# A change to a kernel

A Trainium2 kernel in Tile. Each change is traced through the code before it is run; then its result is given, and at the end why.

## The inputs

From the reference program:

~~~python
D_MODEL = 2048
BATCH = 1
SEQ = 1024
DEPTH = 1
DEC_BATCH = 1
DEC_SEQ = 256
PAST_LEN = 128
GRID_W = 64
NA_HEADS = 8
NA_HEAD_DIM = 128
NA_WIDTH = NA_HEADS * NA_HEAD_DIM
NA_WIN_ROWS = 8
NA_WIN_COLS = 16
ML_HEADS = 4
ML_HEAD_DIM = 256
ML_WIDTH = ML_HEADS * ML_HEAD_DIM
ML_CHUNK = 64
ML_CONV_W = 5
MIX_WIDTH = NA_WIDTH + ML_WIDTH
N_GATE_COLS = 2 * 2 * ML_HEADS
PROJ_COLS = 4 * NA_WIDTH + 5 * ML_WIDTH + N_GATE_COLS
RMS_EPS = 1e-6
kernel_name = 'hymba_na2d_mlstm_bidir_encoder'
_drawn_inputs = setup_inputs
def setup_inputs(seed: int = 0) -> dict:
    key = jax.random.key(seed)
    ks = jax.random.split(key, 12)
    nrm = jax.random.normal
    x_prompt = nrm(ks[0], (BATCH, SEQ, D_MODEL), jnp.float32)
    x_sample = nrm(ks[1], (DEC_BATCH, DEC_SEQ, D_MODEL), jnp.float32)
    ln_w = 1.0 + 0.02 * nrm(ks[2], (DEPTH, D_MODEL), jnp.float32)
    w_in = nrm(ks[3], (DEPTH, D_MODEL, PROJ_COLS), jnp.float32) * (D_MODEL ** -0.5)
    na_rpb = 0.1 * nrm(ks[4], (DEPTH, NA_HEADS, 2 * NA_WIN_ROWS - 1, 2 * NA_WIN_COLS - 1), jnp.float32)
    ml_conv_w = nrm(ks[5], (DEPTH, ML_CONV_W, 2 * ML_WIDTH), jnp.float32) * (ML_CONV_W ** -0.5)
    ml_conv_b = 0.02 * nrm(ks[6], (DEPTH, 2 * ML_WIDTH), jnp.float32)
    ig_b = 0.1 * nrm(ks[7], (DEPTH, 2, 1, ML_HEADS), jnp.float32)
    fg_b = jnp.linspace(3.0, 6.0, ML_HEADS, dtype=jnp.float32)[None, None, None, :] + 0.1 * nrm(ks[8], (DEPTH, 2, 1, ML_HEADS), jnp.float32)
    ml_gate_b = jnp.concatenate([ig_b, fg_b], axis=2)
    ml_norm_w = 1.0 + 0.02 * nrm(ks[9], (DEPTH, ML_WIDTH), jnp.float32)
    w_out = nrm(ks[10], (DEPTH, MIX_WIDTH, D_MODEL), jnp.float32) * (MIX_WIDTH ** -0.5)
    final_norm_w = 1.0 + 0.02 * nrm(ks[11], (D_MODEL,), jnp.float32)
    return {'x_prompt': x_prompt, 'x_sample': x_sample, 'ln_w': ln_w, 'w_in': w_in, 'na_rpb': na_rpb,
            'ml_conv_w': ml_conv_w, 'ml_conv_b': ml_conv_b, 'ml_gate_b': ml_gate_b, 'ml_norm_w': ml_norm_w,
            'w_out': w_out, 'final_norm_w': final_norm_w}
def setup_inputs(seed=0):
    import zlib
    import numpy as np
    out = dict(_drawn_inputs(seed))
    spreads = {}
    factors = {'ln_w': 6.038, 'na_rpb': 7.48, 'ml_conv_b': 8.0, 'ml_norm_w': 8.0, 'final_norm_w': 2.903}
    for name, (base, spread) in spreads.items():
        noise = np.random.default_rng([zlib.crc32(name.encode()), seed]).standard_normal(out[name].shape)
        drawn = base * np.exp(spread * noise) if base else spread * noise
        out[name] = __import__('jax').numpy.asarray(drawn.astype(out[name].dtype))
    for name, factor in factors.items():
        out[name] = (out[name] * factor).astype(out[name].dtype)
    return out
~~~

## The kernel

This version passes the check below. Parts that the changes do not touch are left out, as marked.

~~~python
from contextlib import ExitStack
import concourse.bass as bass
import concourse.tile as tile
from concourse import mybir
from concourse.masks import make_identity
from concourse._compat import with_exitstack
F32 = mybir.dt.float32
F32R = mybir.dt.float32r
AF = mybir.ActivationFunctionType
ALU = mybir.AluOpType
P = 128
D = 2048
KT = D // P
TS = 256
TP = 1024
TT = TS + TP
GA, GB = 768, 512
GSZ, GOF = (GA, GB), (0, GA)
NA_H, ML_H = 8, 4
EPS = 1e-6
NEG = -1.0e30
NCH = 56
HALF = GA // 2
NU = 8
VW, VP = 258, 272
NRA, NWS, NWT, NPC, NPO = 3, 8, 4, 5, 6
NAK = 384
KC0 = (0, 8, 24, 32)
BKIND = (0, 1, 1, 2)
BIAS_S = 6 * NAK
# ... lines 31 to 36 stand in the diff
    tc: tile.TileContext,
    xT: bass.AP,
    xtok: bass.AP,
    w_in: bass.AP,
    w_g: bass.AP,
    w_o: bass.AP,
    lnw: bass.AP,
    rpb_tab: bass.AP,
    conv_w: bass.AP,
    conv_b: bass.AP,
# ... lines 47 to 50 left out
):
    nc = tc.nc
    V, S, G, PE, DM = nc.vector, nc.scalar, nc.gpsimd, nc.tensor, nc.sync
    const = ctx.enter_context(tc.tile_pool(name="const", bufs=1))
    dram = ctx.enter_context(tc.tile_pool(name="spill", bufs=1, space=bass.MemoryType.DRAM))
    ps = ctx.enter_context(tc.tile_pool(name="ps", bufs=3, space=bass.MemoryType.PSUM))
    def f(ap):
        return ap.bitcast(F32)
    def bank(tag, name):
        return ps.tile([P, 512], F32, tag=tag, name=name, bufs=3 if tag == "pr" else 5)
    pT = [dram.tile([P, TT], F32, tag=f"pT{n}", name=f"pT{n}") for n in range(NCH)]
    vD = [dram.tile([TT, 256], F32, tag=f"vD{u}", name=f"vD{u}") for u in range(NU)]
    mixT = [dram.tile([P, TT], F32, tag=f"mx{k}", name=f"mx{k}") for k in range(KT)]
    aD = {
        s: dram.tile([ML_H, T // 256, 2, 256], F32, tag=f"aD{s}", name=f"aD{s}")
        for s, T in (("s", TS), ("p", TP))
# ... lines 67 to 72 stand in the diff
    G.memset(ones, 1.0)
    def tri(t, cm, base, fill_true):
        G.memset(t, fill_true[0])
        G.affine_select(
            out=t, in_=t, pattern=[[-cm, P]], base=base, channel_multiplier=cm,
            compare_op=ALU.is_ge, fill=fill_true[1],
        )
        return t
    mhalf = const.tile([P, 16], F32, tag="mhalf", name="mhalf")
    G.memset(mhalf, -0.5)
    lnw_sb = const.tile([P, KT], F32, tag="lnw", name="lnw_sb")
    DM.dma_start(lnw_sb, lnw)
# ... lines 85 to 87 left out
    def rsqrt_mean(out, ssum, n, count):
        G.tensor_scalar(out, ssum, 1.0 / count, EPS, op0=ALU.mult, op1=ALU.add)
        G.tensor_tensor(out, out, mhalf[:, :n], op=ALU.pow)
    def x_raw(pool, shape, tag, bufs, g, k):
        raw = pool.tile([P, shape], F32, tag=tag, name=f"xr{g}_{k}", bufs=bufs)[:, : GSZ[g]]
        DM.dma_start(raw, xT[:, k, GOF[g] : GOF[g] + GSZ[g]])
        return raw
    def x_square(g, i):
        t, q = divmod(i, 2)
        r0 = GOF[g] + t * P
        raw = wa.tile([P, 1024], F32, tag="ra", name=f"xq{g}_{i}", bufs=NRA)
        DM.dma_start(raw, xtok[r0 : r0 + P, q * 1024 : (q + 1) * 1024])
        S.activation(raw, raw, AF.Square, accum_out=ssq[g][:, t, q : q + 1])
    def x_rstd(g):
        n = GSZ[g] // P
        rc = rcs[g][:, :n]
        V.tensor_reduce(rc, ssq[g][:, :n], axis=mybir.AxisListType.X, op=ALU.add)
        rsqrt_mean(rc, rc, n, float(D))
    def x_stats(g, dgs):
        rc, rb = rcs[g], rbs[g]
        n = GSZ[g] // P // 2
        for c in range(2):
            b = bank("a", f"rsps{g}_{c}")
            dg = dgs(c)
            for t in range(n):
                ts_ = slice(t * P, (t + 1) * P)
                V.tensor_scalar(
                    dg[:, ts_], ident, rc[:, c * n + t : c * n + t + 1], None, op0=ALU.mult
                )
            PE.matmul(b[:, : n * P], ones, dg[:, : n * P], start=True, stop=True)
            V.tensor_copy(rb[:, c * n * P : (c + 1) * n * P], b[:, : n * P])
# ... lines 119 to 128 left out
    def split(hi, lo, src, scale=None):
        if scale is None:
            S.copy(hi, src)
            V.tensor_tensor(lo, src, f(hi), op=ALU.subtract)
        else:
            S.mul(hi, src, scale)
            V.scalar_tensor_tensor(lo, src, scale, f(hi), op0=ALU.mult, op1=ALU.subtract)
    def split_a(hi, lo, src):
        S.copy(hi, src)
        V.tensor_tensor(lo, src, f(hi), op=ALU.subtract)
    def out_scaled(o, src, rb, n):
        if n < KT0:
            V.scalar_tensor_tensor(o, src, float(P) ** -0.5, rb, op0=ALU.mult, op1=ALU.mult)
        else:
            V.tensor_tensor(o, src, rb, op=ALU.mult)
    r_ctx, a_ctx = ExitStack(), ExitStack()
    xr = r_ctx.enter_context(tc.tile_pool(name="xr", bufs=1, side="right"))
    xa = a_ctx.enter_context(tc.tile_pool(name="xa", bufs=1))
    wa = a_ctx.enter_context(tc.tile_pool(name="wa", bufs=2))
    xb11, xg = {}, {}
    for kk in range(8):
        xpool = xr if kk < 4 else xa
        xb11[kk] = xpool.tile([P, 2, HALF], F32R, tag=f"xb{kk}", name=f"xb{kk}")
        for g_ in range(3):
            xg[g_, kk] = xpool.tile([P, 2, 2, HALF], F32R, tag=f"xg{g_}_{kk}", name=f"xg{g_}_{kk}")
    rbs = [xa.tile([P, GA], F32, tag="rstdb0", name="rstdb0"), None]
    XSLOT = {2: (0, 0), 3: (0, 1), 6: (1, 0), 5: (1, 1), 4: (2, 0), 7: (2, 1)}
    def xop(i, kk, b_):
        if i == 1:
            return xb11[kk][:, b_]
        g_, c = XSLOT[i]
# ... lines 160 to 167 left out
    def first_tiles():
        names = ("pr", "pr", "pr", "a", "a", "a", "a", "a")
        pb = [bank(t, f"fb{j}")[:, :HALF] for j, t in enumerate(names)]
        raw = {}
        def ops(g_, kk):
            if (g_, kk) not in xg:
                xg[g_, kk] = xa.tile([P, 2, 2, HALF], F32R, tag=f"xg{g_}_{kk}", name=f"xg{g_}_{kk}")
# ... lines 175 to 190 left out
        def scale(kk, h):
# ... lines 192 to 195 left out
        def sums(kk):
# ... lines 197 to 204 left out
        for kk in range(8):
# ... lines 206 to 239 left out
            xs = {
# ... lines 241 to 254 left out
        Cn = [pc(f"fo{n}") for n in range(4)]
# ... lines 256 to 262 left out
        for kk in range(8 - LAG, 8):
# ... lines 264 to 278 left out
    def conv_taps(dst, src, ct, n, pad):
        S.activation(
            dst[:, :n], src[:, 2 - pad : 2 - pad + n], AF.Identity,
            bias=cb_sb[:, ct : ct + 1], scale=cw_sb[:, ct, 2:3],
        )
        for j in (0, 1, 3, 4):
            a = max(pad - j, 0)
            V.scalar_tensor_tensor(
                dst[:, a:n], src[:, a + j - pad : n + j - pad], cw_sb[:, ct, j : j + 1],
                dst[:, a:n], op0=ALU.mult, op1=ALU.add,
            )
            yield
        S.activation(src[:, :n], dst[:, :n], AF.Tanh, scale=0.5)
        V.scalar_tensor_tensor(
            dst[:, :n], src[:, :n], 1.0, dst[:, :n], op0=ALU.add, op1=ALU.mult
        )
    def finish_a(n1, Cn):
        nm = f"A{n1}"
        for j in range(2):
            if n1 >= NCH:
                break
            if QK0 <= n1 < OT0:
                ct = n1 - QK0 + j
                DM.dma_start(qb[ct], Cn[j][:, GA - 4 :])
                cv = pc(f"{nm}cv{j}")
                yield from conv_taps(cv, Cn[j], ct, GA - 2, 2)
                DM.dma_start(cD[ct][:, : GA - 2], cv[:, : GA - 2])
            else:
                if OT0 <= n1 < ZT0:
                    S.activation(Cn[j], Cn[j], AF.Tanh, scale=0.5)
                elif n1 >= GT0:
                    th = pc(f"{nm}th{j}")
# ... lines 311 to 325 left out
    def pair_a(n1, bg=iter(()), hook=None):
        nm = f"A{n1}"
        tags = ("pr", "pr", "pr", "a", "a", "a", "a")
        order = (1, 5, 6, 4, 7, 2, 3)
        bk = {i: bank(t, f"{nm}b{i}")[:, :HALF] for i, t in zip(order, tags)}
        Cn, C = [], []
        def scaled(q):
            out_scaled(C[q], C[q], rbs[0][:, (q % 2) * HALF : (q % 2 + 1) * HALF], n1)
        def plus(q, src, i):
            V.tensor_tensor(C[q], C[src], bk[i], op=ALU.add)
        def fold(i):
            if i == 1:
                S.copy(C[0], bk[1])
            elif i == 6:
                plus(1, 0, 6)
            elif i == 7:
# ... lines 342 to 347 left out
            elif i == 2:
                plus(0, 0, 2)
                scaled(0)
            elif i == 3:
                plus(1, 1, 3)
                scaled(1)
        for r in range(4):
            if r == 2 and hook is not None:
                hook()
            if r == 3:
                Cn += [pc(f"{nm}c{j}") for j in range(2)]
                C += [Cn[q // 2][:, (q % 2) * HALF : (q % 2 + 1) * HALF] for q in range(4)]
            raw = wa.tile([P, 1024], F32, tag="ra", name=f"{nm}r{r}", bufs=NRA)
            DM.dma_start(raw, w_in[n1 // 2, r])
            A = {(j, f_): raw[:, (2 * j + f_) * 256 :][:, :256] for j in range(2) for f_ in range(2)}
            def summed(i, x, y_, op):
                t = wa.tile([P, 256], F32, tag="wt", name=f"{nm}t{r}{i}", bufs=NWT)
                G.tensor_tensor(t, x, y_, op=op)
                return t
            src = {1: A[0, 0], 4: A[1, 1], 2: A[0, 1]}
            for i in order:
                if i == 5:
                    src[5] = summed(5, A[1, 0], A[1, 1], ALU.add)
                elif i == 6:
                    src[6] = summed(6, src[5], A[0, 0], ALU.subtract)
                elif i == 7:
# ... lines 374 to 379 stand in the diff
                    kk = 2 * r + q
                    mm_c(
                        bk[i], lambda a_: t[:, a_, q * P : (q + 1) * P],
                        lambda b_: xop(i, kk, b_), kk == 0, kk == 7,
                    )
                if r == 3:
                    fold(i)
                elif i in (5, 4, 2):
                    next(bg, None)
        for _ in bg:
            pass
        return finish_a(n1, Cn)
    def gates_a():
        raw = wa.tile([P, 1024], F32, tag="ra", name="gAw", bufs=NRA)
# ... lines 394 to 396 left out
        V.tensor_tensor(ext[0], ab[0], ab[1], op=ALU.add)
        V.tensor_scalar(ext[1], ab[0], -1.0, None, op0=ALU.mult)
        st = []
        for i, src in enumerate((*ab, *ext)):
            t = wsa(f"gAt{i}").rearrange("p h c -> p (h c)")[:, : 8 * 32 + 96]
            G.memset(f(t), 0.0)
# ... lines 403 to 406 left out
        sel = raw[0:32, 512:528]
        V.tensor_tensor(sel, ident[0:32, 0:16], ident[0:32, 16:32], op=ALU.add)
        gs = pc("gAg")
        for th, prods in enumerate((((0, 1), (1, 2)), ((2, 3), (3, 7)))):
            b = bank("a", f"gAb{th}")[:, :HALF]
            n = 0
            for w_, i in prods:
                for kk in range(8):
                    for hl_ in range(2):
                        PE.matmul(
                            b, st[w_][:, kk * 32 : kk * 32 + P], xop(i, kk, hl_),
# ... lines 418 to 420 left out
            V.tensor_copy(gs[0:32, th * HALF : (th + 1) * HALF], b[0:32])
        for tt in range(GA // P):
            b = bank("a", f"gAt{tt}")
            PE.matmul(b[:, :16], gs[0:32, tt * P : (tt + 1) * P], sel, start=True, stop=True)
# ... lines 425 to 435 left out
    w4_sb = const.tile([P, 8], F32, tag="w4", name="w4_sb")
    DM.dma_start(w4_sb, mlnw)
    V.tensor_scalar(w4_sb, w4_sb, 0.25, None, op0=ALU.mult)
    order = [4, 6]
    rest = list(range(KT0, QK0, 2)) + list(range(OT0, NCH, 2))
    for i in range(NU):
        order += [QK0 + 2 * i, NCH + 2 * i, *rest[2 * i : 2 * i + 2]]
    pools = []
    def second_pools():
        r_ctx.close()
        for name, bufs in (("wb", 2), ("xp0", 1)):
            pools.append(ctx.enter_context(tc.tile_pool(name=name, bufs=bufs, side="right")))
    bg = opening
    for i, n1 in enumerate(order):
        bg = pair_a(n1, bg, second_pools if i == len(order) - 1 else None)
# ... lines 451 to 457 left out
    for _ in bg:
        pass
    a_ctx.close()
    wb, xp0 = pools
    late = ctx.enter_context(tc.tile_pool(name="late", bufs=1))
    mask_f, mask_b = (
        tri(late.tile([P, P], F32, tag=n, name=n), cm, 0, (0.0, NEG))
        for n, cm in (("mask_f", -1), ("mask_b", 1))
    )
    xp1 = ctx.enter_context(tc.tile_pool(name="xp1", bufs=1))
    def po(name):
        return wb.tile([P, 520], F32, tag="po", name=name, bufs=NPO)
    def w_piece(src, name):
        raw = wb.tile([P, 1024], F32, tag="wraw", name=f"wr_{name}", bufs=2)
        dst = raw
        if len(src.shape) == 3:
            dst = raw.rearrange("p (j c) -> p j c", j=2)
        DM.dma_start(dst, src)
        return raw
    def w_split(raw, lo_, hi_, name):
        n = hi_ - lo_
# ... lines 479 to 484 stand in the diff
        for r in range(4):
            raw = w_piece(w_in[n1 // 2, r], f"{n1}_{r}")
            t = [w_split(raw, j * 512, j * 512 + 512, f"{n1}_{r}{j}") for j in range(2)]
            for f_ in range(2):
                for q in range(2):
                    xs = X.get(8 * f_ + 2 * r + q)
                    c = (2 * f_ + q) * P
                    first, last = r + f_ + q == 0, r == 3 and f_ == 1 and q == 1
                    for j, passes in enumerate((FORTH, FORTH[::-1])):
                        for m, (wi, xi) in enumerate(passes):
                            PE.matmul(
                                pb[j], t[j][:, wi, c : c + P], xs[xi],
                                start=first and m == 0, stop=last and m == 2,
                            )
        out = []
        for j in range(2):
            o = po(f"pco{n1}_{j}")
            if QK0 <= n1 < OT0:
                ct = n1 - QK0 + j
                DM.dma_start(o[:, 0:4], qb[ct])
                for z in (260, 518):
                    G.memset(o[:, z : z + 2], 0.0)
                out_scaled(
                    o[:, 4:].rearrange("p (s c) -> p s c", s=2)[:, :, :256],
# ... lines 509 to 519 stand in the diff
            if not late:
# ... lines 521 to 544 stand in the diff
        w = 272 if gates else 256
        nt = GB // P
        if gates:
            outs = [bank("a", f"pv{u}_{i}")[:, :w] for i in range(nt)]
        else:
            pb = [bank("pr", f"pv{u}_{i}") for i in range(nt // 2)]
            outs = [pb[t // 2][:, (t % 2) * 256 : (t % 2) * 256 + 256] for t in range(nt)]
        for r in range(4):
            raw = w_piece(w_in[NCH // 2 + u, r], f"v{u}_{r}")
            rawv = raw.rearrange("p (j f q c) -> p f q j c", j=2, f=2, q=2)
            if gates:
                graw = wb.tile([P, 2, 2, 16], F32, tag="wgr", name=f"wg{r}", bufs=2)
# ... lines 557 to 559 left out
            for f_ in range(2):
                t = wb.tile([P, 2, 544], F32R, tag="wsp", name=f"wsv_{u}_{r}_{f_}", bufs=4)
# ... lines 562 to 565 left out
                split(h2, l2, rawv[:, f_])
                if gates:
                    split(t4[:, 0, :, 256:272], t4[:, 1, :, 256:272], graw[:, f_])
                for tt in range(nt):
                    for q in range(2):
                        first, last = r + f_ + q == 0, r == 3 and f_ == 1 and q == 1
                        xh, xl = X.get(8 * f_ + 2 * r + q)
                        for m, (xs, wi) in enumerate(((xh, 0), (xh, 1), (xl, 0))):
                            PE.matmul(
                                outs[tt],
                                xs[:, tt * P : (tt + 1) * P],
                                t[:, wi, q * w : (q + 1) * w],
                                start=first and m == 0 and (gates or tt % 2 == 0),
                                stop=last and m == 2 and (gates or tt % 2 == 1),
                            )
        rc = rcs[1]
        for tt in range(nt):
            o = wb.tile([P, 256], F32, tag="vo", name=f"vo{u}_{tt}", bufs=2)
            S.mul(o, outs[tt][:, :256], rc[:, tt : tt + 1])
            r0 = GA + tt * P
            DM.dma_start(vD[u][r0 : r0 + P, :], o)
            if gates:
                V.scalar_tensor_tensor(
# ... lines 589 to 596 stand in the diff
        return ap.tile([P, 512], dt, tag="mid", name=name, bufs=6)[:, :n]
    def sml(name, n=256, dt=F32):
        return ap.tile([P, 260], dt, tag="sml", name=name, bufs=6)[:, :n]
    def na_tile(tag, shape, name, bufs, dt=F32):
        return ap.tile(shape, dt, tag=tag, name=name, bufs=bufs)
    def na_softmax(nm, qs, ks, nkeys, h, boff):
        b = bank("a", f"{nm}s")
        for i, (a_, b_) in enumerate(((0, 0), (0, 1), (1, 0))):
            PE.matmul(b[:, :nkeys], qs(a_), ks(b_), start=i == 0, stop=i == 2)
# ... lines 606 to 612 left out
        S.activation(st, st, AF.Exp, bias=sm[:, 0:1], scale=-1.0, accum_out=sm[:, 2:3])
        V.reciprocal(sm[:, 3:4], sm[:, 2:3])
        S.mul(st, st, sm[:, 3:4])
        return st
    def na_transpose(nm, st, order, dst):
        b = bank("a", f"{nm}t")
        n = len(order)
        for i, c in enumerate(order):
            PE.transpose(b[:, i * P : (i + 1) * P], st[:, c * P : (c + 1) * P], ident)
        bv = b[:, : n * P].rearrange("p (k q) -> p k q", q=P)
        S.copy(dst[0], bv)
        V.tensor_tensor(dst[1], bv, f(dst[0]), op=ALU.subtract)
    def na_sample(h):
        nm = f"nas{h}"
        qk = na_tile("nqk", [P, 4, TP], f"{nm}qk", 1, F32R)[:, :, :TS]
        for i, src in enumerate((pT[QT0 + h], pT[KT0 + h])):
            raw = na_tile("nraw", [P, 512], f"{nm}r{i}", 2)[:, :TS]
            DM.dma_start(raw, src[:, TP:])
            split(qk[:, 2 * i], qk[:, 2 * i + 1], raw)
        yield
        v = na_tile("nv", [P, 2, 512], f"{nm}v", 2, F32R)
        raw = na_tile("nraw", [P, 512], f"{nm}rv", 2)[:, :TS]
        DM.dma_start(
            raw.rearrange("p (t c) -> p t c", c=P),
            vD[h // 2][TP:, (h % 2) * P : (h % 2 + 1) * P].rearrange("(t p) c -> p t c", p=P),
        )
        split(v[:, 0, :TS], v[:, 1, :TS], raw)
        st = [
            na_softmax(
                f"{nm}_{t}", lambda a_: qk[:, a_, t * P : (t + 1) * P],
                lambda b_: qk[:, 2 + b_, :], TS, h, BIAS_S + t * TS,
# ... lines 644 to 646 left out
        yield
        pt = na_tile("npt", [P, 2, 768], f"{nm}pt", 1, F32R)
        for t in range(2):
            na_transpose(
                f"{nm}_{t}", st[t], (0, 1),
# ... lines 652 to 655 left out
            )
        yield
        b = bank("a", f"{nm}o")
        for c in range(2):
            for i, (a_, b_) in enumerate(((0, 0), (0, 1), (1, 0))):
                PE.matmul(
                    b[:, :TS], v[:, a_, c * P : (c + 1) * P], pt[:, b_, c * TS : (c + 1) * TS],
# ... lines 663 to 669 stand in the diff
        nm = f"nap{h}"
        hd = {}
        def setup():
            t = na_tile("nqk", [P, 4, TP], f"{nm}qk", 1, F32R)
            q, k = ([t[:, 2 * i + z] for z in range(2)] for i in range(2))
            for half in range(2):
                cs = slice(half * 512, half * 512 + 512)
                for w_, t, src in (("q", q, pT[QT0 + h]), ("k", k, pT[KT0 + h])):
                    raw = na_tile("nraw", [P, 512], f"{nm}{w_}r{half}", 2)
                    DM.dma_start(raw, src[:, cs])
                    if w_ == "q":
                        d = [
                            x_[:, cs].rearrange("p (b r c) -> p r b c", b=4, c=16) for x_ in t
                        ]
                        split(*d, raw.rearrange("p (r b c) -> p r b c", b=4, c=16))
# ... lines 685 to 691 stand in the diff
            q, k = hd["q"], hd["k"]
            n2 = f"{nm}_{c4}"
            kc = KC0[c4]
            kv = [x_.rearrange("p (r c) -> p r c", c=64) for x_ in k]
            v = na_tile("nv", [P, 2, 512], f"{n2}v", 2, F32R)
            raw = na_tile("nraw", [P, 512], f"{n2}vr", 2)
            vs = vD[h // 2][:TP, (h % 2) * P : (h % 2 + 1) * P].rearrange("(r c) d -> r c d", c=64)
            for m in range(4):
                DM.dma_start(raw[:, m * P : (m + 1) * P], vs[4 * m : 4 * m + 4, kc : kc + 32, :])
            st = [
                na_softmax(
                    f"{n2}_{rh}",
# ... lines 704 to 709 left out
            yield
            split(v[:, 0], v[:, 1], raw)
            pt = na_tile("npt", [P, 2, 768], f"{n2}pt", 1, F32R)
            for rh in range(2):
                na_transpose(
                    f"{n2}_{rh}", st[rh], ((1, 2, 0), (0, 1, 2))[rh],
# ... lines 716 to 720 left out
            yield
            b = bank("a", f"{n2}o")
            b2 = b.rearrange("p (z c) -> p z c", z=2)
            ends = ((0, 0), (P, 3))
            for o, m in ends:
                PE.matmul(
                    b2[:, :, o : o + P], v[:, 0, m * P : (m + 1) * P],
                    pt[:, :, 512 + o : 512 + o + P], start=m == 0, stop=False,
                    skip_group_check=True,
                )
            osum = na_tile("nst", [P, NAK], f"{n2}os", 3)[:, :256]
            S.copy(osum, b[:, 256:])
            for j, m in enumerate((1, 2)):
                for a_, b_ in ((0, 0), (0, 1), (1, 0)):
                    PE.matmul(
                        b[:, :256], v[:, a_, m * P : (m + 1) * P],
                        pt[:, b_, j * 256 : (j + 1) * 256], start=False, stop=False,
                        skip_group_check=True,
                    )
            for o, m in ends:
                PE.matmul(
                    b[:, o : o + P], v[:, 1, m * P : (m + 1) * P],
                    pt[:, 0, 512 + o : 512 + o + P], start=False, stop=m == 3,
                    skip_group_check=True,
                )
            V.tensor_tensor(osum, osum, b[:, :256], op=ALU.add)
# ... lines 747 to 757 stand in the diff
        yield setup()
# ... lines 759 to 765 stand in the diff
        ]
    def ml_gates(sq, tris):
        nt, t0 = (2, 8) if sq == "s" else (8, 0)
        T = nt * P
        nm = f"mg{sq}"
# ... lines 771 to 779 stand in the diff
        )
        mL = e
        V.scalar_tensor_tensor(e, fg, -1.0, fg, op0=ALU.mult, op1=ALU.max)
        S.activation(e, e, AF.Exp, scale=-1.0)
        S.activation(e, e, AF.Ln, bias=1.0)
        V.tensor_scalar(lf, fg, 0.0, None, op0=ALU.min)
        V.tensor_tensor(lf, lf, e, op=ALU.subtract)
        b = bank("a", f"{nm}tri")
        n8 = nt * 8
        lf2 = lf.rearrange("p t c -> p (t c)")
        for i, m in enumerate((*tris, ones)):
            PE.matmul(b[:, i * n8 : (i + 1) * n8], m, lf2, start=True, stop=True)
        bv = b[:, : 5 * n8].rearrange("p (i t c) -> p i t c", i=5, c=8)
        V.tensor_copy(PL[:, :, 0:4], bv[:, 0, :, 0:4])
        V.tensor_copy(PL[:, :, 4:8], bv[:, 1, :, 4:8])
        V.tensor_copy(EX[:, :, 0:4], bv[:, 2, :, 0:4])
        V.tensor_copy(EX[:, :, 4:8], bv[:, 3, :, 4:8])
        V.tensor_copy(tot, bv[:, 4])
# ... lines 798 to 804 stand in the diff
                b = bank("a", f"{nm}{w_}{c}")
                cn = min(4, nt - c)
                for t in range(cn):
                    PE.transpose(b[0:8, t * P : (t + 1) * P], src[:, c + t, :], ident)
                V.tensor_copy(r[:, c * P : (c + cn) * P], b[0:8, : cn * P])
            rows.append(r[:, :T])
        b = bank("a", f"{nm}mc")
        for d in range(2):
            mr = rma[d][:, :T]
# ... lines 814 to 819 left out
            for t in range(nt):
                PE.transpose(
# ... lines 822 to 827 left out
        S.activation(em, mc, AF.Exp, scale=-1.0)
        V.tensor_tensor(a1, PL, mc, op=ALU.subtract)
        r = rfi[0]
        for c in range(0, nt, 4):
            b = bank("a", f"{nm}a{c}")
            cn = min(4, nt - c)
            for t in range(cn):
                PE.transpose(b[0:8, t * P : (t + 1) * P], a1[:, c + t, :], ident)
            V.tensor_copy(r[:, c * P : (c + cn) * P], b[0:8, : cn * P])
        for d in range(2):
            DM.dma_start(
                aD[sq][:, :, d, :], r[d * 4 : d * 4 + 4, :T].rearrange("h (j c) -> h j c", c=256)
            )
        if nt == 2:
# ... lines 842 to 852 stand in the diff
                compare_op=ALU.is_ge, fill=0.0,
            )
            PE.matmul(b[:, i * n8 : (i + 1) * n8], sel, mc2, start=True, stop=True)
            V.tensor_copy(dst, b[:, i * n8 : (i + 1) * n8].rearrange("p (t c) -> p t c", c=8))
        V.tensor_copy(ei, a1)
        V.tensor_copy(w, bo)
        G.memset(so, 0.0)
        def add(dst, x, y_, op=ALU.add):
            V.tensor_tensor(dst, x, y_, op=op)
        nc_ = nt // 2
        for J in range(nc_):
# ... lines 864 to 868 left out
            for t in (t0_, t1_):
# ... lines 870 to 873 left out
                add(w[:, t, F], w[:, t, F], mL[:, t1_, F], ALU.subtract)
                add(w[:, t, B], w[:, t, B], mF[:, t0_, B], ALU.subtract)
            if 0 < J < nc_ - 1:
                add(so[:, J, :], tot[:, t0_, :], tot[:, t1_, :])
                add(so[:, J, F], so[:, J, F], mL[:, t0_ - 1, F])
                add(so[:, J, F], so[:, J, F], mL[:, t1_, F], ALU.subtract)
                add(so[:, J, B], so[:, J, B], mF[:, t1_ + 1, B])
                add(so[:, J, B], so[:, J, B], mF[:, t0_, B], ALU.subtract)
        for t in (ei, w, so):
            S.activation(t, t, AF.Exp)
        V.tensor_scalar(w, w, 0.5 / 16.0, None, op0=ALU.mult)
        return em, bd, bo, ei, w, so
    def ml_units(sq, h, gates):
        T, off = (TS, TP) if sq == "s" else (TP, 0)
        nc_ = T // 256
        nm = f"ml{sq}{h}"
        em, bd, bo, ei, w, so = gates
        def load_c(name, base, J):
            cv = mid(f"{name}cv", 512).rearrange("p (a c) -> p a c", a=2)
            c0 = off + J * 256
            for dt in range(2):
                DM.dma_start(cv[:, dt, :], cD[base + dt][:, c0 : c0 + 256])
            return cv
# ... lines 897 to 918 left out
        def state_unit(J):
            n1 = f"{nm}a{J}"
            cv = load_c(n1, 8 + 2 * h, J)
# ... lines 922 to 933 left out
            for d in range(2):
# ... lines 935 to 940 left out
                for st in range(2):
                    src, sc = tb[:, st * 256 : (st + 1) * 256], w[:, 2 * J + st, hc : hc + 1]
# ... lines 943 to 963 left out
        def out_unit(J):
            n2 = f"{nm}_{J}"
            c0 = off + J * 256
# ... lines 967 to 983 left out
            for st in range(2):
# ... lines 985 to 991 left out
                for d in range(2):
# ... lines 993 to 1001 left out
                    if st == d:
                        os_ = slice((1 - st) * P, (2 - st) * P)
# ... lines 1004 to 1023 left out
            for d in range(2):
                hc = d * 4 + h
                inter = J != (0, nc_ - 1)[d]
                for e in range(2):
                    if inter:
                        C = Cf if d == 0 else Cr
# ... lines 1030 to 1036 left out
                        S.mul(x, b[:, :VW], ei[:, 2 * J + e, hc : hc + 1])
                    b = bank("a", f"{n2}acc{d}{e}")
# ... lines 1039 to 1049 left out
            hs = mid(f"{n2}hs", 512).rearrange("p (h c) -> p h c", h=2)
            r = ap.tile([P, 8], F32, tag="smr", name=f"{n2}r", bufs=4)
            for e in range(2):
                for d in range(2):
# ... lines 1054 to 1059 left out
                    V.scalar_tensor_tensor(
                        r[:, c : c + 1], acc[d, e][:, 256:257], -1.0, r[:, c : c + 1],
                        op0=ALU.mult, op1=ALU.max,
                    )
                    V.reciprocal(r[:, c : c + 1], r[:, c : c + 1])
                S.mul(hs[:, e, :], acc[0, e][:, :256], r[:, e * 2 : e * 2 + 1])
                V.scalar_tensor_tensor(
                    hs[:, e, :], acc[1, e][:, :256], r[:, e * 2 + 1 : e * 2 + 2], hs[:, e, :],
                    op0=ALU.mult, op1=ALU.add,
                )
                jk = sml(f"{n2}jk{e}")
                S.activation(jk, hs[:, e, :], AF.Square, accum_out=r[:, 4 + e : 5 + e])
            rsqrt_mean(r[:, 6:8], r[:, 4:6], 2, 256.0)
            yield
            tp = bank("a", f"{n2}tp")
            for e in range(2):
                V.tensor_scalar(hs[:, e, :], hs[:, e, :], r[:, 6 + e : 7 + e], None, op0=ALU.mult)
                for et in range(2):
                    PE.transpose(
                        tp[:, et * 256 + e * P : et * 256 + (e + 1) * P],
                        hs[:, e, et * P : (et + 1) * P], ident,
# ... lines 1081 to 1087 stand in the diff
                    o_ = sml(f"{n2}or{et}")[:, :na]
                    DM.dma_start(o_, pT[OT0 + ch][:, c0 : c0 + na])
                    DM.dma_start(zn, pT[ZT0 + ch][:, c0 : c0 + na])
                    V.scalar_tensor_tensor(zn, o_, 1.0, zn, op0=ALU.add, op1=ALU.mult)
                    V.scalar_tensor_tensor(
                        zn, tp[:, et * 256 : et * 256 + na], w4_sb[:, ch : ch + 1], zn,
                        op0=ALU.mult, op1=ALU.mult,
                    )
                if na < 256:
                    S.copy(z_[:, na:], tp[:, et * 256 + na : (et + 1) * 256])
                DM.dma_start(mixT[8 + ch][:, c0 : c0 + 256], z_)
            yield
        if nc_ > 1:
            for J in range(nc_ - 1, -1, -1):
                yield state_unit(J)
        for J in range(nc_):
            yield out_unit(J)
    class LazyX:
        def __init__(self):
            self.t = {}
        def get(self, k):
            if k not in self.t:
                self.t[k] = x_split(x_raw(wb, 520, "po", NPO, 1, k), k, 1)
            return self.t[k]
    def run(*streams):
        active = [[] for _ in streams]
        streams = [list(u) for u in streams]
        with tc.high_priority():
            while any(streams) or any(active):
                for todo, act in zip(streams, active):
                    if todo:
                        act.append(todo.pop(0))
                    for u_ in reversed(list(act)):
                        if next(u_, "end") == "end":
# ... lines 1122 to 1148 stand in the diff
    yD = [dram.tile([P, 1024], F32, tag=f"yD{t}", name=f"yD{t}") for t in range(TT // P)]
    XTAGS = [(xp0 if k in XFIRST else xp1, f"x{z}{k}") for k in range(KT) for z in "hl"]
    def xslot(i, name, dt=F32):
        pool, tag = XTAGS[i]
        return pool.tile([P, GB], dt, tag=tag, name=name)
    def mix_block(kh, th, kk):
        t = mp.tile([P, TH], F32, tag=f"mb{kh}{th}{kk}", name=f"mb{kh}{th}{kk}")
        DM.dma_start(t, mixT[8 * kh + kk][:, th * TH : (th + 1) * TH])
# ... lines 1157 to 1166 left out
    def w_block(kh, nb, kk, name):
        raw = po(f"wb_{name}")[:, :512]
        DM.dma_start(raw, w_o[nb, :, (8 * kh + kk) * 512 : (8 * kh + kk + 1) * 512])
        return raw
    def w_pure(kh, nb, kk, name):
        k = 8 * kh + kk
        if kk % 2 == 0:
            src = w_o[nb, :, k * 512 : (k + 2) * 512]
            pair_of["n"] = pair_of.get("n", -1) + 1
# ... lines 1176 to 1183 left out
        V.tensor_tensor(t, x, y_, op=op)
        return t
    def operands(p, i, kk):
        nm = f"{p}_{i}_{kk}"
        n0, n1 = 2 * p, 2 * p + 1
# ... lines 1189 to 1217 left out
    def y_add(p, q, tt, bk, op=ALU.add):
        V.tensor_tensor(Y[p, q, tt], Y[p, q, tt], bk, op=op)
    def y_init(p, q):
        th, nh = divmod(q, 2)
# ... lines 1222 to 1225 left out
    def y_done(p, q, tt):
        th, nh = divmod(q, 2)
        t, c = th * NT + tt, 2 * p + nh
        jk = mp.tile([P, 512], F32, tag="jk", name=f"jk{p}_{q}_{tt}", bufs=1)
        S.activation(jk, Y[p, q, tt], AF.Square, accum_out=ss[t][:, c : c + 1])
# ... lines 1231 to 1245 left out
        V.tensor_reduce(rs, ss[t], axis=mybir.AxisListType.X, op=ALU.add)
# ... lines 1247 to 1257 left out
    def product(p, i, bk, first, each):
        held = []
        tail = (p, i) == (1, 2)
        def mms(tt, kk, m, w, last):
            for j, (wi, xi) in enumerate(((1, 0), (0, 0), (0, 1))[:: 1 if tt % 2 else -1]):
                PE.matmul(
                    bk[tt], m[xi][:, tt * P : (tt + 1) * P], w[wi],
                    start=first and kk == 0 and j == 0, stop=last and j == 2,
                    skip_group_check=True,
                )
        for kk in range(8):
# ... lines 1269 to 1281 left out
                t = wb.tile([P, 2, 544], F32R, tag="wsp", name=f"wo_{nm}", bufs=4)
# ... lines 1283 to 1299 left out
    for p in range(2):
# ... lines 1301 to 1309 left out
        def c11_second():
            if p == 0:
                y_init(p, 0)
            bk = p_banks(p, 0)
# ... lines 1314 to 1319 left out
        bk = p_banks(p, 1)
# ... lines 1321 to 1323 left out
        ch = p_banks(p, 2)
        product(p, 1, ch, True, reads(ch, (0, ALU.add), done=0 if p == 0 else None))
        y_init(p, 2)
        product(p, 6, ch, False, reads(ch, (1, ALU.add)))
        product(p, 7, ch, False, reads(ch, (2, ALU.add), (3, ALU.add), done=3))
        bk = p_banks(p, 3)
        product(p, 4, bk, True, reads(bk, (2, SUB), done=2, fin=1))
        bk = p_banks(p, 4)
        product(p, 3, bk, True, reads(bk, (1, ALU.add), done=1))
        if p:
            c11_second()
def _layout(inputs):
# ... lines 1336 to 1338 left out
    xT = np.ascontiguousarray(x.reshape(TT, KT, P).transpose(2, 1, 0))
# ... lines 1340 to 1346 left out
    ch = np.concatenate([cols[n] for n in ("q", "k", "g", "qk", "mo", "mz", "v", "mv")], axis=1)
    nb = NCH + 2 * NU
    w_in = np.ascontiguousarray(
# ... lines 1350 to 1360 left out
    def table(qr, qc, kr, kc, rows):
        wr = min(8, rows)
        rs = np.clip(qr - wr // 2, 0, rows - wr)[:, None]
        cs = np.clip(qc - 8, 0, 48)[:, None]
# ... lines 1365 to 1368 left out
    kk = np.arange(NAK)
# ... lines 1370 to 1373 left out
    kk = np.arange(TS)
# ... lines 1375 to 1412 left out
~~~

## The check

Each version is built for the chip and then run in the instruction-level simulator with its race detector on. The run must end, and the outputs must be finite and agree with the reference within bounds. A version can fail by a data race, a semaphore race, a deadlock, NaN or inf, wrong values, a read of memory that it has not written, or a refusal by the build. The simulator fills memory that was never written with NaN and refuses most reads of bytes that still belong to an earlier tile. Tile gives a tile its slot at its first write; tiles of one tag take their slots in the order in which the code first writes them, while other ready work may be reordered; a deadlock over slots is found when the kernel is built. The race detector takes semaphore waits and drains, with what follows from them, as order. Queue order serves between TensorE's matmuls and transposes, except in the row-tile case below; on another engine it does not order a compute instruction's write after an earlier compute instruction's read, whatever the distance. It also counts as data races, when nothing orders them, two engines on one PSUM bank and 32-partition quadrant, reads included; two matmuls from different row tiles of one tiling mode into one bank and quadrant; and two Pool instructions in which different Q7 cores both read or both write the same 16 partitions, the cores being counted from each operand's start partition. A wait on an engine's compute instruction covers its earlier compute instructions. Most reads of SBUF or PSUM bytes last written under another tensor's name are refused, padding included.

## Change 1, to the kernel above

~~~diff
--- before.py
+++ after.py
@@ -31,6 +31,11 @@
 LAG = 2
 XFIRST = (0, 1, 8, 9, 2, 3, 10, 11, 4, 5)
 QT0, KT0, GT0, QK0, OT0, ZT0 = 0, 8, 16, 24, 40, 48
+SECOND = (
+    GT0, QK0 + 8, GT0 + 2, QK0, KT0, GT0 + 4, OT0, GT0 + 6, ZT0, OT0 + 2, ZT0 + 2,
+)
+LATE = (4, 6)
+SUMS = (6, 5, 7, 3)
 @with_exitstack
 def kernel_body(
     ctx: ExitStack,
@@ -67,6 +72,10 @@
     }
     cD = [dram.tile([P, TT], F32, tag=f"cD{n}", name=f"cD{n}") for n in range(16)]
     qb = [dram.tile([P, 4], F32, tag=f"qb{n}", name=f"qb{n}") for n in range(16)]
+    sD = {
+        (n, i): dram.tile([P, 1024], F32, tag=f"sD{n}_{i}", name=f"sD{n}_{i}")
+        for n in SECOND for i in SUMS
+    }
     ident = const.tile([P, P], F32, tag="ident", name="ident")
     make_identity(nc, ident)
     ones = const.tile([P, P], F32, tag="ones", name="ones")
@@ -374,6 +383,8 @@
                     src[7] = summed(7, A[0, 0], A[1, 0], ALU.subtract)
                 elif i == 3:
                     src[3] = summed(3, A[0, 1], src[6], ALU.subtract)
+                if n1 in SECOND and i in SUMS:
+                    DM.dma_start(sD[n1, i][:, r * 256 : (r + 1) * 256], src[i])
                 t = wsa(f"{nm}s{r}{i}")
                 split_a(t[:, 0], t[:, 1], src[i])
                 for q in range(2):
@@ -479,6 +490,11 @@
         t = wb.tile([P, 2, 544], F32R, tag="wsp", name=f"ws_{name}", bufs=4)
         split(t[:, 0, :n], t[:, 1, :n], raw[:, lo_:hi_])
         return t
+    def conv_b(o, ct):
+        cv = po(f"pcv{ct}")
+        yield from conv_taps(cv, o, ct, 516, 0)
+        DM.dma_start(cD[ct][:, GA - 2 : TP], cv[:, 0:258])
+        DM.dma_start(cD[ct][:, TP:], cv[:, 260:516])
     FORTH = ((0, 1), (0, 0), (1, 0))
     def proj_pair(n1, X, late=False):
         pb = [bank("pr", f"pc{n1}_{j}") for j in range(2)]
@@ -509,11 +525,8 @@
                     pb[j].rearrange("p (s c) -> p s c", s=2),
                     rbs[1].rearrange("p (s c) -> p s c", s=2), n1,
                 )
-                cv = po(f"pcv{n1}_{j}")
-                for _ in conv_taps(cv, o, ct, 516, 0):
+                for _ in conv_b(o, ct):
                     pass
-                DM.dma_start(cD[ct][:, GA - 2 : TP], cv[:, 0:258])
-                DM.dma_start(cD[ct][:, TP:], cv[:, 260:516])
                 continue
             o = o[:, :GB]
             out_scaled(o, pb[j], rbs[1], n1)
@@ -521,24 +534,18 @@
                 DM.dma_start(pT[n1 + j][:, GA:], o)
             out.append(o)
         return out
-    def late_gate(n1, k0, X):
-        os_ = None
-        if k0 >= 8:
-            os_ = proj_pair(n1, X, True)
-            for o_ in os_:
-                S.activation(o_, o_, AF.Tanh, scale=0.5)
-            n1 += ZT0 - OT0
-        for j, z_ in enumerate(proj_pair(n1, X, True)):
-            k = k0 + j
+    def late_gate(ch, X):
+        os_ = proj_pair(OT0 + ch, X, True)
+        for o_ in os_:
+            S.activation(o_, o_, AF.Tanh, scale=0.5)
+        for j, z_ in enumerate(proj_pair(ZT0 + ch, X, True)):
+            k = 8 + ch + j
             th = po(f"lt{k}")[:, :GB]
             S.activation(th, z_, AF.Tanh, scale=0.5)
             V.scalar_tensor_tensor(z_, th, 1.0, z_, op0=ALU.add, op1=ALU.mult)
-            sc = 0.5
-            if k >= 8:
-                V.scalar_tensor_tensor(z_, os_[j], 1.0, z_, op0=ALU.add, op1=ALU.mult)
-                sc = w4_sb[:, k - 8 : k - 7]
+            V.scalar_tensor_tensor(z_, os_[j], 1.0, z_, op0=ALU.add, op1=ALU.mult)
             DM.dma_start(th, mixT[k][:, GA:])
-            V.scalar_tensor_tensor(z_, th, sc, z_, op0=ALU.mult, op1=ALU.mult)
+            V.scalar_tensor_tensor(z_, th, w4_sb[:, k - 8 : k - 7], z_, op0=ALU.mult, op1=ALU.mult)
             DM.dma_start(mixT[k][:, GA:], z_)
     def proj_v(u, X):
         gates = u == NA_H // 2
@@ -589,8 +596,6 @@
                     gt[:, GA // P + tt, :], outs[tt][:, 256:272], rc[:, tt : tt + 1], gb_sb,
                     op0=ALU.mult, op1=ALU.add,
                 )
-    att_ctx = ExitStack()
-    ap = att_ctx.enter_context(tc.tile_pool(name="att", bufs=2))
     def hf(name):
         return ap.tile([P, 4 * VP], F32R, tag="hf", name=name, bufs=8)
     def mid(name, n=512, dt=F32):
@@ -663,7 +668,8 @@
                     start=c == 0 and i == 0, stop=c == 1 and i == 2,
                 )
         o = na_tile("nst", [P, NAK], f"{nm}ot", 3)[:, :TS]
-        S.copy(o, b[:, :TS])
+        DM.dma_start(o, pT[GT0 + h][:, TP:])
+        V.scalar_tensor_tensor(o, b[:, :TS], 0.5, o, op0=ALU.mult, op1=ALU.mult)
         DM.dma_start(mixT[h][:, TP:], o)
         yield
     def na_prompt(h):
@@ -685,7 +691,7 @@
                     else:
                         split(t[0][:, cs], t[1][:, cs], raw)
             o = na_tile("not", [P, TP], f"{nm}o", 1)
-            DM.dma_start(o[:, :GA], pT[GT0 + h][:, :GA])
+            DM.dma_start(o, pT[GT0 + h][:, :TP])
             hd["q"], hd["k"], hd["o"] = q, k, o
             yield
         def block(c4):
@@ -747,11 +753,9 @@
             ov = hd["o"].rearrange("p (r c) -> p r c", c=64)
             bv = osum.rearrange("p (r c) -> p r c", c=16)
             cs = slice(c4 * 16, c4 * 16 + 16)
-            ng = GA // 64
             V.scalar_tensor_tensor(
-                ov[:, :ng, cs], bv[:, :ng], 0.5, ov[:, :ng, cs], op0=ALU.mult, op1=ALU.mult
+                ov[:, :, cs], bv, 0.5, ov[:, :, cs], op0=ALU.mult, op1=ALU.mult
             )
-            S.copy(ov[:, ng:, cs], bv[:, ng:])
             if c4 == 3:
                 DM.dma_start(mixT[h][:, :TP], hd["o"])
             yield
@@ -759,7 +763,7 @@
         for c4 in range(4):
             yield block(c4)
     def ml_tris():
-        t = mid("tris")
+        t = xs2.tile([P, 512], F32, tag="gm", name="tris", bufs=2)
         return [
             tri(t[:, i * P : (i + 1) * P], cm, base, (1.0, 0.0))
             for i, (cm, base) in enumerate(((-1, 0), (1, 0), (1, -1), (-1, -1)))
@@ -771,9 +775,9 @@
         ig = gt[:, t0 : t0 + nt, 0:8]
         fg = gt[:, t0 : t0 + nt, 8:16]
         def sm(name):
-            return ap.tile([P, nt, 8], F32, tag=f"{nm}{name}", name=f"{nm}{name}", bufs=1)
+            return late.tile([P, nt, 8], F32, tag=f"{nm}{name}", name=f"{nm}{name}")
         bd, bo, em = (sm(n) for n in ("bd", "bo", "em"))
-        tmp = mid(f"{nm}tmp")
+        tmp = xs2.tile([P, 512], F32, tag="gm", name=f"{nm}tmp", bufs=2)
         lf, e, PL, EX, tot, mc, a1, mF = (
             tmp[:, i * nt * 8 : (i + 1) * nt * 8].rearrange("p (t c) -> p t c", c=8)
             for i in range(8)
@@ -798,7 +802,10 @@
         V.tensor_tensor(bd, ig, PL, op=ALU.subtract)
         V.tensor_tensor(bo, ig, EX, op=ALU.add)
         rows = []
-        rfi, rma = ([f(hf(f"{nm}r{w_}{i}"))[0:8, :TP] for i in range(2)] for w_ in "im")
+        rfi, rma = (
+            [xs2.tile([8, TP], F32, tag="gr", name=f"{nm}r{w_}{i}", bufs=4) for i in range(2)]
+            for w_ in "im"
+        )
         for r_, (w_, src) in enumerate((("f", lf), ("i", ig))):
             r = rfi[r_]
             for c in range(0, nt, 4):
@@ -842,11 +849,11 @@
             return em, bd, bo, None, None, None
         F, B = slice(0, 4), slice(4, 8)
         ei, w = (sm(n) for n in ("ei", "w"))
-        so = ap.tile([P, nt // 2, 8], F32, tag=f"{nm}so", name=f"{nm}so", bufs=1)
+        so = late.tile([P, nt // 2, 8], F32, tag=f"{nm}so", name=f"{nm}so")
         b = bank("a", f"{nm}mp")
         mc2 = mc.rearrange("p t c -> p (t c)")
         for i, (base, cm, dst) in enumerate(((1 - P, 1, mL), (0, -1, mF))):
-            sel = mid(f"{nm}sel{i}", P)
+            sel = po(f"{nm}sel{i}")[:, :P]
             G.memset(sel, 1.0)
             G.affine_select(
                 out=sel, in_=sel, pattern=[[0, P]], base=base, channel_multiplier=cm,
@@ -1081,7 +1088,7 @@
                     )
             for et in range(2):
                 ch = 2 * h + et
-                na = min(max(GA - c0, 0), 256)
+                na = min(max(GA - c0, 0), 256) if 2 * h in LATE else 256
                 z_ = sml(f"{n2}zr{et}")
                 zn = z_[:, :na]
                 if na:
@@ -1122,27 +1129,139 @@
                             act.remove(u_)
     X = LazyX()
     rbs[1] = late.tile([P, GB], F32, tag="rstdb1", name="rstdb1")
+    s_ctx, att_ctx = ExitStack(), ExitStack()
+    xs2 = s_ctx.enter_context(tc.tile_pool(name="xs2", bufs=1))
+    sums = {}
+    def operand_sums():
+        for kk in range(8):
+            raw = xs2.tile([P, 2, 512], F32, tag="raw2", name=f"xq2_{kk}", bufs=3)
+            for h in range(2):
+                DM.dma_start(raw[:, h], xT[:, kk + 8 * h, GA:])
+                S.mul(raw[:, h], raw[:, h], lnw_sb[:, kk + 8 * h : kk + 8 * h + 1])
+            a, b, c, d = (raw[:, h, t * 256 : (t + 1) * 256] for h in range(2) for t in range(2))
+            V.tensor_tensor(d, d, b, op=ALU.subtract)
+            V.tensor_tensor(b, b, a, op=ALU.subtract)
+            V.tensor_tensor(a, d, a, op=ALU.add)
+            V.tensor_tensor(c, c, a, op=ALU.subtract)
+            for h in range(2):
+                t = xs2.tile([P, 2, 512], F32R, tag=f"s{h}{kk}", name=f"xs{h}_{kk}")
+                split(t[:, 0], t[:, 1], raw[:, h])
+                sums[h, kk] = t
+    XS2 = {1: (0, 0), 2: (8, 0), 3: (8, 1)}
+    XS3 = {6: (0, 0), 5: (0, 1), 4: (1, 0), 7: (1, 1)}
+    BLOCK = {1: 0, 2: 1, 4: 3}
+    def pair_s(n1, tag, bg):
+        nm = f"S{n1}"
+        bx, by, bz = (bank(tag, f"{nm}b{i}")[:, :256] for i in "xyz")
+        conv = QK0 <= n1 < OT0
+        off = (4, 262) if conv else (0, 256)
+        Cn = [po(f"{nm}c{j}") for j in range(2)]
+        c0, c1, c2, c3 = (Cn[j][:, o : o + 256] for j in range(2) for o in off)
+        steps = (
+            (1, bx, True), (2, by, True), (6, bx, False), (5, bz, True), (7, bx, False),
+            (3, bz, False), (4, bx, False),
+        )
+        for s_, (i, bk, first) in enumerate(steps):
+            raw = xs2.tile([P, 1024], F32, tag="raw2", name=f"{nm}r{i}", bufs=3)
+            if i in BLOCK:
+                DM.dma_start(
+                    raw.rearrange("p (r c) -> p r c", r=4),
+                    w_in[n1 // 2].rearrange("r p c -> p r c")[
+                        :, :, BLOCK[i] * 256 : (BLOCK[i] + 1) * 256
+                    ],
+                )
+            else:
+                DM.dma_start(raw, sD[n1, i])
+            for q in range(2):
+                pool = (wb, xs2)[q]
+                t = pool.tile([P, 2, 544], F32R, tag="wsp", name=f"{nm}s{i}{q}", bufs=(4, 3)[q])
+                split(t[:, 0, :512], t[:, 1, :512], raw[:, q * 512 : (q + 1) * 512])
+                for k in range(4):
+                    kk = 4 * q + k
+                    if i in XS2:
+                        f_, c = XS2[i]
+                        xs = [z[:, c * 256 : (c + 1) * 256] for z in X.get(kk + f_)]
+                    else:
+                        g_, c = XS3[i]
+                        xs = [sums[g_, kk][:, z, c * 256 : (c + 1) * 256] for z in range(2)]
+                    for m, (wi, xi) in enumerate(FORTH):
+                        PE.matmul(
+                            bk, t[:, wi, k * P : (k + 1) * P], xs[xi],
+                            start=first and kk == 0 and m == 0, stop=kk == 7 and m == 2,
+                            skip_group_check=True,
+                        )
+            if i == 1:
+                S.copy(c0, bx)
+            elif i == 2:
+                V.tensor_tensor(c0, c0, by, op=ALU.add)
+            elif i == 6:
+                S.copy(c1, bx)
+            elif i == 5:
+                S.copy(c2, bz)
+            elif i == 7:
+                V.tensor_tensor(c3, bx, c2, op=ALU.add)
+            elif i == 3:
+                V.tensor_tensor(c1, c1, bz, op=ALU.add)
+            if s_ % 2:
+                next(bg, None)
+        for _ in bg:
+            pass
+        rb = [rbs[1][:, c * 256 : (c + 1) * 256] for c in range(2)]
+        out_scaled(c2, bx, rb[0], n1)
+        out_scaled(c3, c3, rb[1], n1)
+        if conv:
+            out_scaled(c0, c0, rb[0], n1)
+            out_scaled(c1, c1, rb[1], n1)
+        else:
+            out_scaled(Cn[0][:, :GB], Cn[0][:, :GB], rbs[1], n1)
+        return finish_s(n1, Cn)
+    def finish_s(n1, Cn):
+        for j, o in enumerate(Cn):
+            if QK0 <= n1 < OT0:
+                ct = n1 - QK0 + j
+                DM.dma_start(o[:, 0:4], qb[ct])
+                for z in (260, 518):
+                    G.memset(o[:, z : z + 2], 0.0)
+                yield from conv_b(o, ct)
+                continue
+            o = o[:, :GB]
+            if OT0 <= n1 < ZT0:
+                S.activation(o, o, AF.Tanh, scale=0.5)
+            elif n1 >= GT0:
+                th = po(f"S{n1}th{j}")[:, :GB]
+                S.activation(th, o, AF.Tanh, scale=0.5)
+                V.scalar_tensor_tensor(o, th, 1.0, o, op0=ALU.add, op1=ALU.mult)
+            DM.dma_start(pT[n1 + j][:, GA:], o)
+            yield
+    proj_v(4, X)
+    x_stats(1, lambda c: po(f"xdg1_{c}")[:, :256])
+    with tc.high_priority():
+        tris = ml_tris()
+        gates = {sq: ml_gates(sq, tris) for sq in ("p", "s")}
+    proj_v(0, X)
+    proj_pair(QT0, X)
+    operand_sums()
+    bg = iter(())
+    for i, n in enumerate(SECOND):
+        bg = pair_s(n, ("pr", "a")[i % 2], bg)
+    for _ in bg:
+        pass
+    s_ctx.close()
+    ap = att_ctx.enter_context(tc.tile_pool(name="att", bufs=2))
     for i in range(ML_H):
-        proj_v(4 + i, X)
-        if i == 0:
-            x_stats(1, lambda c: mid(f"xdg1_{c}", 256))
-        for n in (QK0 + 8 + 2 * i, QK0 + 2 * i):
-            proj_pair(n, X)
-        if i == 0:
-            with tc.high_priority():
-                tris = ml_tris()
-                gates = {sq: ml_gates(sq, tris) for sq in ("p", "s")}
-        proj_v(i, X)
-        for n in (QT0 + 2 * i, KT0 + 2 * i):
-            proj_pair(n, X)
+        if i:
+            proj_v(4 + i, X)
+            for n in (QK0 + 8 + 2 * i, QK0 + 2 * i):
+                proj_pair(n, X)
+            proj_v(i, X)
+            for n in (QT0 + 2 * i, KT0 + 2 * i):
+                proj_pair(n, X)
         run(
             [u for sq in ("s", "p") for u in ml_units(sq, i, gates[sq])],
             [u for h in (2 * i, 2 * i + 1) for u in (na_sample(h), *na_prompt(h))],
         )
-    for ch in range(0, 8, 2):
-        late_gate(OT0 + ch, 8 + ch, X)
-    for h in range(0, NA_H, 2):
-        late_gate(GT0 + h, h, X)
+    for ch in LATE:
+        late_gate(ch, X)
     att_ctx.close()
     mp = ctx.enter_context(tc.tile_pool(name="mp", bufs=1))
     TH, NT = TT // 2, TT // P // 2
~~~

### Trace

1. The hunks, in order.
- Constants `SECOND` (16, 32, 18, 24, 8, 20, 40, 22, 48, 42, 50), `LATE` (4, 6), `SUMS`.
- DRAM tiles `sD[n, i]`, [128, 1024].
- `pair_a` stores `src[i]` into `sD`.
- `conv_b` is split out of `proj_pair` (tag "po").
- `late_gate(ch, X)` keeps only the mLSTM branch.
- Pool `att` opens later.
- `na_sample` and `na_prompt` read the gate from `pT[GT0 + h]` over all tokens.
- `ml_tris` and `ml_gates` move to `xs2` ("gm", "gr"), `late` and "po".
- `na` becomes 256 unless `2 * h in LATE`.
- New `operand_sums`, `pair_s`, `finish_s`, pool `xs2`, banks "pr" and "a", new main order.

2. `sD` coverage. `order` holds `rest` = 8..22 and 40..54, plus 24..38, so every entry of `SECOND` passes through `pair_a`. For r = 0..3, columns r·256..(r+1)·256 are stored, 1024 in all. The store reads a "wt" tile after `summed` writes it; for i = 1, 4, 2 no store is made. `pair_s` reads `sD` only for i = 6, 5, 7, 3, all written.

3. Operand layout. In `pair_a`, `A[j, f_]` starts at column (2j + f_)·256 and chunk q belongs to kk = 2r + q. In `pair_s`, `raw` is (r, 256), so `raw[:, q*512 + k*128]` is r = 2q + k//2, chunk k%2, kk = 4q + k. For q = 1, k = 3: r = 3, kk = 7. `BLOCK` {1: 0, 2: 1, 4: 3} gives A11, A12, A22, matching `src = {1: A[0, 0], 4: A[1, 1], 2: A[0, 1]}`.

4. Activation sums. With a = B11, b = B12, c = B21, d = B22:
- d ← B22 − B12 (T3).
- b ← B12 − B11 (T1).
- a ← d + a = B22 − B12 + B11 (T2).
- c ← B21 − T2 (−T4).
`XS3` gives 6→T2, 5→T1, 4→−T4, 7→T3. `XS2` gives 1→B11, 2→B21, 3→B22 from `X`. The weights are S1 = A21 + A22, S2 = S1 − A11, S3 = A11 − A21, S4 = A12 − S2. Whether `x_split` scales by `lnw_sb` as `operand_sums` does lies in lines 119 to 128, left out.

5. Accumulation in `pair_s`, with Pi the product of step i.
- i = 1: bx = P1, copied to c0.
- i = 2: c0 += P2, which is C11.
- i = 6: bx = P1 + P6, copied to c1.
- i = 5: bz = P5, copied to c2.
- i = 7: bx = P1 + P6 + P7; c3 = bx + P5 = C22.
- i = 3: bz = P5 + P3; c1 = P1 + P6 + P5 + P3 = C12.
- i = 4: bx gains A22·(−T4), giving C21; `out_scaled(c2, bx, rb[0], n1)` overwrites c2 after c3 has read it.
Do the written-bits survive between steps? bx, by and bz are three full-bank tiles, and `start` is set once per bank. The Trainium skill, "PSUM — Partial Sum Buffer", states that a first matmul clears bits only in its own bank, that engine reads in mid-group are allowed when synchronised, and that `last_mm` changes nothing. Tile serialises engines on one bank, so each copy precedes the next matmul there.

6. PSUM slots. "pr" has 3 and `pair_s` takes 3; "a" has 5 and it takes 3. All are released by `out_scaled` before the function returns; `finish_s` holds no bank.

7. Can "po" (6 slots) deadlock? `X` is filled entirely inside `proj_v(4, X)`, kk 0..15, so no lazy raw tile comes later. Pair 16 holds Cn (2). During pair 32: its c0 tile is written at s_ = 0; at s_ = 1 `next(bg)` takes th0, stores and frees Cn[0] of pair 16; at s_ = 3 c2 is written and th1 taken. Peak: five. During pair 18, the background is the conv pair 32: Cn (2), cv (1), own Cn (2). The three `next` calls consume three taps, and `for _ in bg` finishes both convolutions; the second cv makes at most six, and the first cv is freed by its stores without needing a slot. The last `bg` is drained before `s_ctx.close()`.

8. Other tags. "raw2" carries shapes of 4 KiB each, 3 slots, each freed after its splits. "gm" has 2: `tris` and `tmp` for "p"; `tmp` for "s" waits for the first `tmp`, whose last readers are in `ml_gates("p")`. `sel` moved to "po", so it does not need a third "gm" slot. "gr" has 4 and each call uses four [8, 1024] tiles; the "s" set waits on "p" readers only. The returned `em, bd, bo, ei, w, so` sit in `late`, which outlives `xs2`. `w` is filled by `V.tensor_copy(w, bo)`, `so` by memset.

9. Conv tile coverage. `off` = (4, 262): columns 0:4 come from `qb`, 4:260 from c0, 260:262 from memset, 262:518 from c1, 518:520 from memset. `conv_taps` with n = 516, pad = 0 reads up to column 520. Every byte is written under that tile. In the plain case `[:, :GB]` is c0 and c1 exactly.

10. Who writes the second-group columns before each read?
- Gates 16, 18, 20, 22: `pT[16..23][:, GA:]` by `finish_s`, as z·(1 + tanh), then scaled by 0.5 in both attention paths. Columns `:GA` come from `finish_a`.
- Heads 0 and 1: q by `proj_pair(QT0, X)`, k by pair 8, v by `proj_v(0)`; conv for mLSTM h = 0 by pairs 24 and 32.
- mLSTM h = 0, 1: na = 256; `pT[40..43]` with tanh and `pT[48..51]` with silu form, from pairs 40, 42, 48, 50.
- h = 2, 3: na stays limited to GA, and `late_gate(4)`, `late_gate(6)` finish k = 12..15.
In `na_sample`, `o` is loaded before the multiply, which has one PSUM input.

11. Moved reads. `ml_gates` now precedes `proj_pair`; it needs `gt`, whose second-group tiles come from `proj_v(4, X)`, traced first. `rbs[1]` comes from `x_stats(1)` before any `out_scaled`. `mid` and `hf` use `ap` only inside `run`, after it is bound.

12. Space. `xs2` per partition: sums 16 × 4096 = 65,536; "raw2" 12,288; "wsp" 3 × 4,352 = 13,056; "gr" 16,384; "gm" 4,096; total 111,360 bytes. Beside it: `X` 32 × 2,048 = 65,536; `wb` "po" 12,480, "wraw" 8,192, "wsp" 17,408, "vo" 2,048, "wgr" 512, total 40,640; `late` about 4,900; `const` at least 1,200. The sum is near 223,600 bytes. The Trainium skill, "SBUF — State Buffer", gives 229,376 active and about 212,992 with the descriptor scratch reserved.

13. That figure is tested against the passing code. `att` there held "hf" 34,816, "mid" 12,288, "sml" 6,336, "nqk" 16,384, "nraw" 4,096, "nv" 8,192, "npt" 6,144, "nst" 4,608, "not" 4,096: 96,960, plus the gate tiles, "smr" and tiles in lines left out. With the same `X`, `wb` and `const` beside it, and a `late` of 3,072 without the gate tiles, the tiles listed alone reach at least about 207,400, leaving under 6 KiB for the rest under the lower limit. The first phase gives more: x operands 8 × (3,072 + 18,432) = 172,032, `rstdb0` 3,072, "ra" 12,288, "wt" 4,096, five `pc` tiles of 768 floats 15,360, and eight `wsa` tiles of 2 × 256 floats 16,384: 223,232 before `const`. The passing kernel thus exceeds 212,992, and the budget in force is a higher one. The new phase, near 223,600, sits a few thousand bytes under 229,376.

14. Weighing. The algebra, bank bits, slot counts and DRAM coverage all close. The riskiest new access is the re-entry into bx after it has been read; `start=first and kk == 0 and m == 0` on private banks, together with `skip_group_check=True`, closes it. The remaining risk is the narrow SBUF margin, whose exact total depends on unprinted tiles, and would show as a refusal at build. The forecast is a pass.

Verdict before the run: it passes the check (chance of passing: 72 in 100).

### Result

The version passed the check.

## Why change 1 passed

A near version produced NaN or inf:

~~~text
NonfiniteError: sD0_6_193 has 131072 nan elements, 100%
~~~

From that version to this one:

~~~diff
--- before.py
+++ after.py
@@ -33,5 +33,5 @@
 QT0, KT0, GT0, QK0, OT0, ZT0 = 0, 8, 16, 24, 40, 48
 SECOND = (
-    GT0, QK0 + 8, GT0 + 2, QK0, QT0, KT0, GT0 + 4, OT0, GT0 + 6, ZT0, OT0 + 2, ZT0 + 2,
+    GT0, QK0 + 8, GT0 + 2, QK0, KT0, GT0 + 4, OT0, GT0 + 6, ZT0, OT0 + 2, ZT0 + 2,
 )
 LATE = (4, 6)
@@ -1240,4 +1240,5 @@
         gates = {sq: ml_gates(sq, tris) for sq in ("p", "s")}
     proj_v(0, X)
+    proj_pair(QT0, X)
     operand_sums()
     bg = iter(())
~~~

The weakest link is the DRAM spill `sD`. Its one writer is in `pair_a`: `DM.dma_start(sD[n1, i][:, r * 256 : (r + 1) * 256], src[i])`. So `pair_s` may only be given pairs that `pair_a` ran. `order` holds 4, 6, 24..38, 56..70 and `rest` (8..22, 40..54). All eleven entries of `SECOND` are in it, and r = 0..3 fills 1024 columns. This rule comes from the code.

The near version also listed `QT0` = 0 in `SECOND`. Pair 0 is not in `order`; it is likely computed by `first_tiles`, whose body is mostly left out. The tiles `sD[0, i]` were declared and never stored. In `pair_s`, steps i = 1 and 2 load from `w_in`, and i = 6 is the first to run `DM.dma_start(raw, sD[n1, i])`. The message names that tile, `sD0_6_193`, and its 131072 NaN elements are 128 × 1024, the whole tile, as the simulator fills unwritten memory. On a chip the load would bring in stale HBM bytes as weights (not run).

This version drops `QT0` from `SECOND`, so that load is never issued. The added `proj_pair(QT0, X)` reads `w_in` directly and writes `pT[0]` and `pT[1]` in columns `GA:` before heads 0 and 1 read them.

The trace in hindsight. Step 2 decided it: "every entry of `SECOND` passes through `pair_a`". Step 10 traced q for heads 0 and 1 to `proj_pair(QT0, X)`.

Step 7, "Peak: five", is false: in code order pair 32 holds four "po" tiles, at s_ = 1 and again at s_ = 3. Step 12 gave `late` "about 4,900"; its printed tiles sum to 4,672. Step 6, "All are released by `out_scaled`", holds for bx only: by is last read by the add into c0 at i = 2, and bz by the add into c1 at i = 3.

Step 13 guessed the shapes of `pc` and `wsa`, step 12 inferred the size of `X`, and step 10 credited `finish_a` with stores in left-out lines. The pass settles that the SBUF total fits the build, and closes step 4's doubt on the `lnw_sb` scaling.

To carry over. When a change spills intermediates in one loop and reloads them in another from a list of indices, expand both index lists and confirm that every index read is one the writing loop visits. Indices handled by a separate opening routine need their own path.
